# A change to a kernel

A Trainium2 kernel in raw Bass. Each change is traced through the code before it is run; then its result is given, and at the end why.

## The inputs

From the reference program:

~~~python
D_MODEL = 1024
BATCH = 1
SEQ = 512
DEPTH = 2
N_MIXERS = 4
EXPAND = 2
D_INNER = EXPAND * D_MODEL
EPS = 1e-6
SSD_HEAD_DIM = 64
SSD_HEADS = D_INNER // SSD_HEAD_DIM
SSD_GROUPS = 8
SSD_HPG = SSD_HEADS // SSD_GROUPS
SSD_STATE = 128
SSD_CONV = 5
SSD_CHUNK = 128
SSD_CONV_DIM = D_INNER + 2 * SSD_GROUPS * SSD_STATE
SSD_PROJ = D_INNER + SSD_CONV_DIM + 2 * SSD_HEADS
GLA_HEADS = 4
GLA_DK = D_MODEL // 2 // GLA_HEADS
GLA_DV = D_INNER // GLA_HEADS
GLA_RANK = 16
GLA_NORMALIZER = 16.0
GLA_CHUNK = 64
GLA_QK = GLA_HEADS * GLA_DK
GLA_PROJ = 2 * GLA_QK + 2 * D_INNER + 2 * GLA_RANK
HY_ORDER = 2
HY_SHORT = 3
HY_EMB = 33
HY_BANDS = (HY_EMB - 1) // 2
HY_FFN = 64
HY_INNER = 2
HY_FAST_PCT = 0.3
HY_SLOW_PCT = 1.5
HY_TARGET = 1e-2
HY_PROJ = (HY_ORDER + 2) * D_INNER
HY_FILT = 2 * HY_ORDER * D_INNER
ML_HEADS = 4
ML_DH = D_INNER // ML_HEADS
ML_DK = ML_DH // 2
ML_CONV = 5
ML_CHUNK = 64
ML_PROJ = 3 * D_INNER + 4 * ML_HEADS
DEPTH_2 = 1
CONV_CH = D_MODEL // 2
def setup_inputs(seed=0):
    out = dict(first_inputs(seed))
    for name, value in second_inputs(seed + 1).items():
        if name != "x":
            out[name + "_2"] = value
    return out
def setup_inputs(seed=0):
    import zlib
    import numpy as np
    out = dict(_drawn_inputs(seed))
    spreads = {}
    factors = {'ssd_d': 5.594,
     'ssd_gnorm': 3.005,
     'gla_norm': 3.199,
     'gla_b_gate': 8.0,
     'gla_onorm': 6.421,
     'norm_mix_g_2': 6.617,
     'conv_b_2': 4.364,
     'conv_ln_g_2': 7.59,
     'conv_ln_b_2': 8.0,
     'q_norm_g_2': 8.0,
     'kv_norm_g_2': 8.0,
     'norm_xattn_g_2': 8.0,
     'norm_mem_g_2': 8.0,
     'norm_mlp_g_2': 10.12,
     'final_norm_g_2': 7.969}
    for name, (base, spread) in spreads.items():
        noise = np.random.default_rng([zlib.crc32(name.encode()), seed]).standard_normal(out[name].shape)
        drawn = base * np.exp(spread * noise) if base else spread * noise
        out[name] = jnp.asarray(drawn.astype(out[name].dtype))
    for name, factor in factors.items():
        out[name] = (out[name] * factor).astype(out[name].dtype)
    return out
~~~

## The kernel

This version passes the check below. Parts that the changes do not touch are left out, as marked.

~~~python
from concourse import mybir
from contextlib import ExitStack
F32 = mybir.dt.float32
F32R = mybir.dt.float32r
I32 = mybir.dt.int32
ACT = mybir.ActivationFunctionType
ALU = mybir.AluOpType
AX = mybir.AxisListType
P = 128
T = 512
NT = T // P
D = 1024
# ... lines 13 to 16 left out
SG = 8
SH = 32
HPG = SH // SG
HD = 64
GW = SI // SG
GH = 4
# ... lines 23 to 55 left out
def add_units(c, views, tiles, m=P):
    first = len(c.units)
    for v in views:
# ... lines 59 to 62 left out
        c.tiles_before.append(c.tiles_before[-1] + tiles)
# ... lines 64 to 79 left out
def split_hi(c, act, n):
# ... lines 81 to 84 left out
    if n >= WS:
        act.wait_ge(c.tile_done, c.tiles_before[n - WS + 1])
    act.activation(w_view(c, n)[0], raw_view(c, n), ACT.Copy).then_inc(c.w_rounded, 1)
def split_lo(c, dve, n):
# ... lines 89 to 93 left out
    dve.tensor_tensor(lo, raw_view(c, n), hi.bitcast(F32), ALU.subtract).then_inc(c.w_split, 1)
# ... lines 95 to 98 left out
def stream_products(c, pe, n, xh, xl, width=T, ready=None):
# ... lines 100 to 105 left out
    for j in range(cols // rows):
        t = c.tiles_before[n] + j
# ... lines 108 to 115 left out
        last.then_inc(c.tile_done, 1)
# ... lines 117 to 159 left out
def scale_tile(c, act, nx, m, final):
    act.wait_ge(*final)
    act.activation(c.uh[:, m, :], c.h[:, m, :], ACT.Copy, scale=nx.gain(m)).then_inc(c.v_rounded, 1)
def scale_rest(c, dve, nx, m):
    dve.wait_ge(c.v_rounded, nx.v + m + 1)
    dve.scalar_tensor_tensor(out=c.ul[:, m, :], in0=c.h[:, m, :], scalar=nx.gain(m),
                             in1=c.uh[:, m, :].bitcast(F32), op0=ALU.mult, op1=ALU.subtract).then_inc(c.v_rest, 1)
# ... lines 167 to 182 left out
        split_lo(c, dve, n)
    dve.wait_ge(c.rooted, 2 * nx.ones + 2)
    refine_rstd(dve, c.refined, nx.fine, c.rstd, c.newton, c.q[0][:, :], D)
    split_lo(c, dve, nx.n + 3)
# ... lines 187 to 194 stand in the diff
    kview = lambda c0: w_in[:, c0:c0 + P].rearrange("(k p) m -> p k m", p=P)
    X0, B0, C0 = SI, 2 * SI, 2 * SI + SG * P
    NU, NI = SSD_SLOTS, SSD_ROUNDS
    add_units(c, [w_in[:, 3 * SI:3 * SI + 64].rearrange("(k p) m -> p k m", p=P)], 1, 64)
    plan, n = {}, len(c.units)
    for i in range(NI):
        for k in range(NU):
            if (i, k) in SSD_OUT:
                g, half = SSD_OUT[i, k]
                v = w_out[g * GW:(g + 1) * GW, half * 512:half * 512 + 512].rearrange("(k p) m -> p k m", p=P)
                add_units(c, [v], 4)
            elif k in (0, 1) and 0 < i <= SG:
                add_units(c, [kview((i - 1) * GW + k * P)], 1)
            elif k in (2, 3, 5, 6) and i < SG:
# ... lines 209 to 211 left out
            plan[i, k] = n
            n += 1
    return plan
def ssd_stage(nc, c, A, plan, gain):
# ... lines 216 to 220 left out
    c.next_unit = end = first + 1 + len(plan)
    nx = NextNorm(c, gain)
    with ExitStack() as ctx:
        sb = lambda n, s, d=F32: ctx.enter_context(nc.sbuf_tensor("ssd_" + n, s, d))
        c.first_semaphores = []
        sem = stage_semaphores(nc, "ssd_", c.first_semaphores)
        dtc = sb("dt_cols", [P, NT, 64])
        wc = sb("w_cols", [P, NT, 64])
        et = sb("total_cols", [P, NT, 64])
# ... lines 230 to 237 stand in the diff
            pb = lambda n, s, d=F32: pre.enter_context(nc.sbuf_tensor("dt_" + n, s, d))
            xrow, xn = pb("x_rows", [P, NT, D]), pb("x_normed", [P, NT, D])
            prow = pb("param_rows", [P, len(c.ptiles), P])
# ... lines 241 to 257 left out
            dt_tile = c.tiles_before[first]
# ... lines 259 to 305 left out
            def _(pe):
# ... lines 307 to 337 left out
                last.then_inc(c.tile_done, 1)
# ... lines 339 to 348 left out
            def _(act):
# ... lines 350 to 362 left out
                for t in (3,):
                    act.activation(xn[:, t, :], xrow[:, t, :], ACT.Copy, scale=rx[:, t:t + 1]).then_inc(s_xn, 1)
                split_hi(c, act, first)
                act.wait_ge(s_par, 1)
                for k in range(KT):
                    act.wait_ge(s_ut, k + 1)
                    act.activation(c.uh[:, k, :], c.q[k % 4][:, :], ACT.Copy, scale=par[:, gn + k:gn + k + 1])\
# ... lines 370 to 373 left out
                act.wait_ge(c.tile_done, dt_tile + 1)
# ... lines 375 to 381 left out
                for k in range(KT):
                    act.wait_ge(s_ht, k + 1)
                    act.activation(c.h[:, k, :], c.q[k % 4][:, :], ACT.Copy).then_inc(s_h, 1)
# ... lines 385 to 387 left out
            def _(dve):
# ... lines 389 to 396 left out
                for k in range(KT):
                    dve.wait_ge(s_uh, k + 1)
                    dve.scalar_tensor_tensor(out=c.ul[:, k, :], in0=c.q[k % 4][:, :],
                                             scalar=par[:, gn + k:gn + k + 1], in1=c.uh[:, k, :].bitcast(F32),
                                             op0=ALU.mult, op1=ALU.subtract).then_inc(s_ul, 1)
# ... lines 402 to 427 left out
                dve.tensor_scalar(la[:, :], dt[:, :], vec[:, 2:3], -1.0, ALU.mult, ALU.mult).then_inc(s_d1, 1)
                dve.wait_ge(s_d1, 4)
                dve.wait_ge(s_go, 3)
                dve.tensor_tensor_scan(cum[0:32, :], go[0:32, :], la[0:32, :], 0.0, ALU.mult, ALU.add)\
                   .then_inc(s_v, 1)
                dve.tensor_tensor_scan(cum[32:64, ::-1], go[32:64, ::-1], la[32:64, ::-1], 0.0, ALU.mult,
# ... lines 434 to 441 left out
                    dve.tensor_copy(par[h * HD:(h + 1) * HD, a:a + SH // 2],
                                    skips[h * HD:(h + 1) * HD, h:SH:2]).then_inc(s_par, 1)
                fn, mn = at["final_norm"], at["norm_mix_g_2"]
                dve.tensor_tensor(c.both[:, :], par[:, fn:fn + KT], par[:, mn:mn + KT], ALU.mult)\
# ... lines 446 to 453 stand in the diff
        xp = mb("x_pair", [P, NT, 2, P])
        work = mb("work", [P, 3, T])
        xw = mb("xw", [P, 2, 3, GW])
        bt = mb("b_tok", [P, T])
        cbm = mb("cb", [P, 2, T])
        steps = mb("cum_steps", [P, RING, 2, HPG, P])
        mm = mb("m", [P, 2, HPG, P])
        st = mb("state", [P, 3, 2 * GW])
        ex = mb("exp_cum", [P, 4, T])
        y = mb("y", [P, 2, T])
        parts = mb("state_parts", [P, 2 * (T - P)])
        rstd = parts[:, 0:T]
        s_fin = sem("y_complete")
# ... lines 467 to 473 stand in the diff
         s_join, s_decay, s_t2, s_m, s_y, s_con, s_st, s_int, s_ee, s_asm, s_sq, s_nrm,
         s_rs, s_yn, s_yh, s_yl) = (sem(n) for n in (
             "centre_tap", "taps", "conv_done", "gate_done", "transposed", "cb_products",
# ... lines 477 to 480 left out
        G = range(SG)
        CONV = {2: 0, 3: 1, 5: 2, 6: 3}
# ... lines 483 to 485 left out
        for g in range(1, SG):
# ... lines 487 to 490 left out
        def conv_tile(g, j):
            return (2 * g, 2 * g + 1, 2 * SG + g, 3 * SG + g)[j]
# ... lines 493 to 501 left out
        def unit_in(i, k):
            return plan.get((i, k))
        def before(i, k):
            return (i, k - 1) if k else (i - 1, NU - 1)
        def tile_of(i, k):
            return c.tiles_before[plan[i, k]]
        part = Parts()
        @part.sync
        def _(sp):
            def load_steps(j):
                t, g = j % NT, j // NT
                if j >= RING:
                    sp.wait_ge(s_m, j - RING + 1)
# ... lines 515 to 525 left out
            def unit_from(i, k):
                return min(plan[s] for s in plan if s >= (i, k))
            after = {}
            for j in range(RING, NT * SG):
                i, k = (j - RING) // NT + 1, (j - RING) % NT + 3
                after.setdefault(unit_from(i, k) + 4, []).append(j)
            for g in range(1, SG):
                after.setdefault(unit_from(g + 1, 1) + 4, []).append(-g)
            for n in range(first, end + 3):
                if n == first + 5:
                    sp.wait_ge(s_v, 13)
                    for d in range(2):
                        rows = cum[32 * d:32 * (d + 1), :]
# ... lines 539 to 556 left out
        def _(pool):
# ... lines 558 to 575 left out
            for i, k in slots:
                g = i - 1
                if k == 0 and i - 2 in G:
                    complete(i - 2, 1)
                if g not in G:
# ... lines 581 to 585 left out
                if 2 <= k <= 5:
# ... lines 587 to 590 left out
                    if n >= 2:
                        pool.wait_ge(s_m, n - 1)
# ... lines 593 to 595 left out
                        pool.tensor_tensor(ways[d].rearrange("p (h l) -> p h l", h=HPG),
                                           again(cbm[:, d, t * P:(t + 1) * P], HPG),
                                           spread(head(dtc, d, t, g), P), ALU.mult).then_inc(s_t2, 1)
                    pool.wait_ge(s_t2, 3 * n + 2)
                    pool.tensor_tensor(ways[0], ways[0], ways[1], ALU.add).then_inc(s_t2, 1)
                if k < 7:
                    join_steps(i, k)
            c.second_mixer_set_up(pool, [(s_nrm, SG), (s_y, 4 * SG), (s_st, 7 * SG), (s_m, 4 * SG)])
            add_squares(c, pool)
        @part.tensor
        def _(pe):
            def y_intra(g, t):
                pe.wait_ge(s_m, 4 * g + t + 1)
                if t == 0:
                    pe.wait_ge(s_xp, 3 * g + 3)
# ... lines 611 to 616 left out
                last.then_inc(s_y, 1)
            def contributions(g, j):
# ... lines 619 to 623 left out
                if j == 2:
                    pe.wait_ge(s_st, 7 * g + 1)
# ... lines 626 to 631 left out
            def y_inter(g, p, d):
                dst = q[(2, 3, 4, 2)[2 * p + d]]
                if (p, d) == (0, 0):
                    pe.wait_ge(s_st, 7 * g + 7)
# ... lines 636 to 643 left out
                    last = pe.matmul(dst[:, b], st[:, j, a], cmat(g)[:, b], start=True, stop=True)
                last.then_inc(s_int, 1)
            for i, k in slots:
                g, f = i - 1, i - 2
# ... lines 648 to 654 stand in the diff
                if (i, k) == (0, 4):
                    pe.wait_ge(s_v, 13)
                    pe.wait_ge(s_h, KT)
                    for j, src in enumerate((dt, la, cum)):
# ... lines 659 to 662 left out
                if (i, k) == (0, 5):
                    pe.wait_ge(s_v, 15)
                    pe.matmul(q[0][:, 0:NT * 64], c.ones[:, :], flat(lac), start=True, stop=True).then_inc(s_t, 1)
                if k == 1 and f in G:
# ... lines 667 to 669 left out
                    last.then_inc(s_nrm, 1)
                if g not in G:
# ... lines 672 to 703 left out
        @part.scalar
        def _(act):
            act.wait_ge(s_par, 2)
            for i, k in slots:
                g, f = i - 1, i - 2
                pi, pk = before(i, k)
                if (pi, pk) in plan and pk in CONV:
                    cj = CONV[pk]
                    t, ct = tile_of(pi, pk), conv_tile(pi, cj)
                    act.wait_ge(c.tile_done, t + 1)
                    if cj == 2 and pi:
                        act.wait_ge(s_cb, pi)
                    if cj == 3 and pi >= 2:
# ... lines 717 to 722 left out
                if (i, k) == (0, 7):
                    act.wait_ge(s_v, 17)
                    act.activation(cumc[:, :, :], cumc[:, :, :], ACT.Exp).then_inc(s_a, 1)
                    act.activation(flat(et), q[0][:, 0:NT * 64], ACT.Exp).then_inc(s_a, 1)
                if pk in (0, 1) and pi - 1 in G:
                    t = tile_of(pi, pk)
                    act.wait_ge(c.tile_done, t + 1)
                    if pi >= 3:
                        act.wait_ge(s_fin, 6 * (pi - 2))
                    act.activation(zs[:, (pi - 1) % 2, pk, :], bank(c, t)[:, :], ACT.Copy)\
# ... lines 733 to 735 left out
                if pi == NI - 1 and pk in (4, 7):
                    for j in range(4):
                        final = free_value(c, tile_of(pi, pk) + j)
                        scale_tile(c, act, nx, (pk - 4) // 3 * 4 + j, final)
                        square_tile(c, act, (pk - 4) // 3 * 4 + j, final)
                if k in (4, 5) and g in G:
# ... lines 742 to 744 left out
                if k == 1 and g in G:
                    act.wait_ge(s_tx, g + 1)
                    if g:
                        act.wait_ge(s_y, 4 * g)
                    for b in range(2):
                        src = q[b][:, :].rearrange("p (t j m) -> p t j m", t=2, j=2)
                        act.activation(xp[:, 2 * b:2 * b + 2, :, :], src, ACT.Copy).then_inc(s_xp, 1)
                    if g:
                        act.wait_ge(s_con, 3 * g)
                    act.activation(bt[:, :], q[2][:, :], ACT.Copy).then_inc(s_xp, 1)
                if k == 1 and f in G:
                    act.wait_ge(s_fin, 6 * f + 6)
                    act.wait_ge(s_y, 4 * f + 4)
                    for p in range(2):
                        act.activation(squares[:, p, :], y[:, p, :], ACT.Square).then_inc(s_sq, 1)
                if k == 2 and f in G:
                    act.wait_ge(s_nrm, f + 1)
                    act.activation(rstd, q[4][:, :], ACT.Ln, scale=1.0 / GW, bias=c.eps[:, 0:1])\
                       .then_inc(s_rs, 1)
                    act.wait_ge(s_rs, 2 * f + 1)
# ... lines 765 to 773 stand in the diff
                    act.wait_ge(s_v, 16)
                    for d in range(2):
                        for h in range(HPG):
                            col = 32 * d + HPG * pg + h
# ... lines 778 to 784 left out
                if k == 7:
                    if i in G:
                        for j in CONV:
# ... lines 788 to 791 left out
                    if g in G:
# ... lines 793 to 798 left out
        def _(dve):
# ... lines 800 to 802 left out
            def close(i, k, j):
                f, half = SSD_OUT[i, k]
                t, m = tile_of(i, k) + j, half * 4 + j
                dve.wait_ge(c.tile_done, t + 1)
                if f:
                    dve.wait_ge(*free_value(c, tile_of(*SSD_AT[f - 1, half]) + j))
                dve.tensor_tensor(c.h[:, m, :], c.h[:, m, :], bank(c, t)[:, :], ALU.add)\
                   .then_inc(c.bank_free[t % SB], 1)
            def assemble(g, p):
                base = 6 * g + 3 * p
                dve.wait_ge(s_y, 4 * g + 4)
# ... lines 814 to 817 left out
                if g:
                    dve.wait_ge(s_yh, g)
# ... lines 820 to 822 left out
                for d, a in ((0, slice(P, T)), (1, slice(0, T - P))):
                    dve.tensor_tensor(parts[:, d * (T - P):(d + 1) * (T - P)], q[(2, 3, 4, 2)[2 * p + d]][:, a], ex[:, 2 * p + d, a],
                                      ALU.mult)\
                       .then_inc(s_asm, 1)
            for i, k in slots:
                g, f = i - 1, i - 2
                pi, pk = before(i, k)
                if (pi, pk) in plan and pk in CONV:
                    cj = CONV[pk]
                    t, ct = tile_of(pi, pk), conv_tile(pi, cj)
                    dve.wait_ge(s_center, 4 * pi + cj + 1)
                    dst, src = conv_out(pi, cj), bank(c, t)
                    for tp, last in ((0, 0), (1, 0), (3, 0), (4, 1)):
                        o = tp - 2
                        a, b = max(0, -o), T - max(0, o)
# ... lines 838 to 846 left out
                if (i, k) == (0, 5):
                    dve.wait_ge(s_t, 1)
                    dve.tensor_copy(flat(dtc), q[1][:, 0:NT * 64]).then_inc(s_v, 1)
                    dve.tensor_copy(flat(lac), q[2][:, 0:NT * 64]).then_inc(s_v, 1)
                    dve.tensor_copy(flat(at_cols), q[3][:, 0:NT * 64]).then_inc(s_v, 1)
                if (i, k) == (0, 6):
                    dve.wait_ge(s_t, 2)
                    dve.wait_ge(s_v, 16)
                    dve.tensor_tensor(flat(cumc), q[0][:, 0:NT * 64], flat(at_cols), ALU.subtract).then_inc(s_v, 1)
                if (i, k) == (0, 7):
                    dve.wait_ge(s_a, 5)
                    dve.tensor_tensor(flat(wc), flat(dtc), flat(cumc), ALU.mult).then_inc(s_v, 1)
                if (pi, pk) in SSD_OUT:
                    of, half = SSD_OUT[pi, pk]
                    for j in range(1, 4):
                        close(pi, pk, j)
                        if of == SG - 1:
                            scale_rest(c, dve, nx, half * 4 + j - 1)
                    if of == SG - 1:
                        scale_rest(c, dve, nx, half * 4 + 3)
                if (i, k) == (NI - 1, 0):
                    assemble(f, 1)
                if unit_in(i, k) is not None:
                    split_lo(c, dve, unit_in(i, k) + 2)
                    if (i, k) in SSD_OUT:
# ... lines 872 to 878 stand in the diff
                if k == 1 and g in G:
                    if g:
                        dve.wait_ge(s_t2, 12 * g)
                    else:
# ... lines 883 to 900 left out
                if k == 2 and f in G:
# ... lines 902 to 906 left out
                if 2 <= k <= 5 and g in G:
# ... lines 908 to 910 left out
                    if 4 * g + t >= 2:
                        dve.wait_ge(s_y, 4 * g + t - 1)
                    if t < 2 and g:
                        dve.wait_ge(s_nrm, g)
                    dve.tensor_tensor(mm[:, t % 2, :, :].rearrange("p h l -> p (h l)"), work[:, t % 2, :],
                                      steps[:, (4 * g + t) % RING, 0, :, :].rearrange("p h l -> p (h l)"), ALU.mult)\
                       .then_inc(s_m, 1)
                if 3 <= k <= 5 and g in G:
                    j = k - 3
                    dve.wait_ge(s_con, 3 * g + j + 1)
                    if j == 0:
                        if g:
                            dve.wait_ge(s_int, 4 * g)
                        dve.tensor_copy(st[:, 0, :], q[2][:, :]).then_inc(s_st, 1)
                    else:
                        dve.wait_ge(s_st, 7 * g + 3 * j - 2)
                        for d, t in ((0, j), (1, NT - 1 - j)):
                            s4 = lambda e: st[:, e, d * GW:(d + 1) * GW].rearrange("p (h m) -> p h m", h=HPG)
                            dve.tensor_tensor(s4(j), s4(j - 1), spread(head(et, d, t, g), HD), ALU.mult)\
                               .then_inc(s_st, 1)
                        dve.wait_ge(s_st, 7 * g + 3 * j)
                        dve.tensor_tensor(st[:, j, :], st[:, j, :], q[2 + j % 2][:, :], ALU.add)\
                           .then_inc(s_st, 1)
                if k == 7 and g in G:
# ... lines 935 to 939 left out
GLA_OUT.update({(3, 10 + j): (2, j, 1) for j in range(4)})
GLA_OUT.update({(4, 0): (2, 4, 2), (4, 1): (2, 6, 1), (4, 2): (2, 7, 1)})
GLA_Z = {(i, k): j for i in range(GH) for j, k in enumerate((6, 7, 9, 11) if i == 0 else (6, 7, 8, 9))}
def gla_units(c, A):
# ... lines 944 to 947 left out
    plan, n = {}, len(c.units)
    for i in range(GH + 1):
        for k in range(NU):
# ... lines 951 to 960 left out
            plan[i, k] = n
            n += 1
    return plan
def gla_stage(nc, c, A, plan, gain, gains):
# ... lines 965 to 970 left out
    c.next_unit = end = first + 1 + len(plan)
    nx = NextNorm(c, gains, sums=2)
    STEPS = [(0, 0), (1, NT - 1), (0, 1), (1, NT - 2), (0, 2), (1, NT - 3)]
    with ExitStack() as ctx:
        sb = lambda n, s, d=F32: ctx.enter_context(nc.sbuf_tensor("gla_" + n, s, d))
# ... lines 976 to 997 left out
        yh, yl = sb("y_hi", [P, 4, T], F32R), sb("y_lo", [P, 4, T], F32R)
        q = c.q
        (s_zero, s_gate, s_act, s_lg, s_cen, s_small, s_e, s_kc, s_qc, s_g, s_hi, s_lo, s_att, s_kt, s_kth, s_ktl,
         s_am, s_ath, s_atl, s_vt, s_vth, s_vtl, s_con, s_cs, s_st, s_sth, s_stl, s_in, s_sq, s_rs, s_on,
         s_ot, s_y, s_yh, s_yl, s_z) = (sem(n) for n in (
# ... lines 1003 to 1008 left out
        G = range(GH)
        def unit_in(i, k):
            return plan.get((i, k))
        def before(i, k):
            return (i, k - 1) if k else (i - 1, NU - 1)
        def tile_of(i, k):
            return c.tiles_before[plan[i, k]]
# ... lines 1016 to 1018 left out
        def y_cut(f, half):
            if f == GH - 1:
                return ((qh, ql), (kh, kl))[half]
            a = slice(2 * half, 2 * half + 2)
            return yh[:, a, :], yl[:, a, :]
# ... lines 1024 to 1043 left out
        c.second_mixer_set_up, c.load_gate_weights = set_up, load_gate_weights
# ... lines 1045 to 1048 left out
        def _(pe):
# ... lines 1050 to 1068 left out
            for i, k in slots:
                g, f = i, i - 1
                n = unit_in(i, k)
                if n is not None:
                    if (i, k) in GLA_OUT:
                        e = GLA_OUT[i, k][0]
                        stream_products(c, pe, n, lambda j: y_cut(e, j // 2)[0][:, j % 2, :],
                                        lambda j: y_cut(e, j // 2)[1][:, j % 2, :],
                                        ready=lambda j: (s_yl, 2 * e + 1 + j // 2))
                    else:
                        stream_products(c, pe, n, lambda j: c.uh[:, j, :], lambda j: c.ul[:, j, :])
                if k < 2 and f in G:
                    pe.wait_ge(s_on, 4 * f + 4)
                    if k == 1:
                        pe.wait_ge(s_y, 4 * f + 2)
# ... lines 1084 to 1088 left out
                if g not in G:
                    continue
                if k == 0:
                    if g:
                        pe.wait_ge(s_on, 4 * g)
                    else:
                        pe.wait_ge(*free_value(c, c.tiles_before[first]))
# ... lines 1096 to 1111 left out
                if k == 4:
                    pe.wait_ge(s_lo, 4 * g + 4)
                    pe.wait_ge(s_lg, 6 * g + 6)
                    if g:
                        pe.wait_ge(s_y, 4 * g)
# ... lines 1117 to 1145 left out
        def _(act):
# ... lines 1147 to 1151 left out
            def round_y(f, half):
                a = slice(2 * half, 2 * half + 2)
                act.wait_ge(s_y, 4 * f + 2 * half + 2)
                if 0 < f < GH - 1 and not half:
                    act.wait_ge(c.tile_done, c.tiles_before[plan[f, 13] + 1])
                act.activation(y_cut(f, half)[0][:, :, :], zs[:, a, :], ACT.Copy).then_inc(s_yh, 1)
            for n in range(first, first + 2):
                split_hi(c, act, n)
            for i, k in slots:
                g, f = i, i - 1
                pi, pk = before(i, k)
                if unit_in(i, k) is not None:
                    split_hi(c, act, unit_in(i, k) + 2)
                if GLA_OUT.get((pi, pk), (0,))[0] == GH - 1:
                    _, m0, tiles = GLA_OUT[pi, pk]
# ... lines 1167 to 1171 left out
                if k == 0 and f in G:
# ... lines 1173 to 1185 left out
                if k == 1 and g in G:
# ... lines 1187 to 1196 left out
                if k == 2 and g in G:
# ... lines 1198 to 1205 left out
                    act.activation(qh[:, :, :], ep[:, :, :], ACT.Copy).then_inc(s_hi, 1)
                    act.activation(kh[:, :, :], em[:, :, :], ACT.Copy).then_inc(s_hi, 1)
                if i == GH and k in (1, 2):
                    round_y(f, k - 1)
                if 4 <= k <= 7 and g in G:
# ... lines 1211 to 1214 left out
                    act.activation(vh[:, :, j * P:(j + 1) * P], q[4][:, :].rearrange("p (t v) -> p t v", t=NT),
                                   ACT.Copy).then_inc(s_vth, 1)
                if k == 5 and g in G:
                    act.wait_ge(s_kt, g + 1)
                    for d in range(2):
                        act.activation(kh[:, d, :], q[2 + d][:, :], ACT.Copy).then_inc(s_kth, 1)
                    act.wait_ge(s_am, 3 * g + 3)
                    act.activation(ath[:, :], con[:, :], ACT.Copy).then_inc(s_ath, 1)
                if k in (5, 6) and f in G and i < GH:
                    round_y(f, k - 5)
                if 8 <= k <= 13 and g in G:
# ... lines 1226 to 1229 left out
                    if m:
                        act.wait_ge(s_st, m)
                    act.activation(con[:, :], q[4][:, :], ACT.Copy, scale=dif[:, d, t:t + 1]).then_inc(s_cs, 1)
                    act.wait_ge(s_st, m + 1)
# ... lines 1234 to 1236 left out
                    act.activation(sth[:, d, :], st[:, d, :], ACT.Copy, scale=mid[:, d, nt:nt + 1])\
# ... lines 1238 to 1252 left out
        def _(dve):
            def rest_y(f, half):
                a = slice(2 * half, 2 * half + 2)
                dve.wait_ge(s_yh, 2 * f + half + 1)
                hi, lo = y_cut(f, half)
                dve.tensor_tensor(lo[:, :, :], zs[:, a, :], hi[:, :, :].bitcast(F32), ALU.subtract)\
                   .then_inc(s_yl, 1)
            for n in range(first, first + 2):
                split_lo(c, dve, n)
            t = c.tiles_before[first]
            dve.wait_ge(c.tile_done, t + 1)
            dve.tensor_tensor(glt[:, :], bank(c, t)[0:32, :], c.rstd[0:32, :], ALU.mult)\
               .then_inc(c.bank_free[t % SB], 1)
            for i, k in slots:
                g, f = i, i - 1
                pi, pk = before(i, k)
                if (pi, pk) in plan and (pi, pk) not in GLA_OUT:
                    t = tile_of(pi, pk)
                    dve.wait_ge(c.tile_done, t + 1)
                    inc = (c.bank_free[t % SB], 1)
                    if pk == 0:
# ... lines 1274 to 1277 left out
                    elif pk == 1:
# ... lines 1279 to 1281 left out
                    elif pk < 6:
                        if pk > 2 or pi:
                            dve.wait_ge(s_vt, 4 * pi + pk - 2)
                        dve.tensor_tensor(vf[:, :], bank(c, t)[:, :], c.rstd, ALU.mult).then_inc(*inc)
                    else:
                        j = GLA_Z[pi, pk]
                        if j == 0 and pi:
                            dve.wait_ge(s_yh, 2 * pi)
                            dve.wait_ge(s_yl, 2 * pi)
                        dve.tensor_tensor(zs[:, j, :], bank(c, t)[:, :], c.rstd, ALU.mult).then_inc(*inc)
                if (pi, pk) in GLA_OUT:
                    e, m0, tiles = GLA_OUT[pi, pk]
                    for m in range(m0, m0 + tiles):
                        t = out_tile(e, m)
                        dve.wait_ge(c.tile_done, t + 1)
# ... lines 1297 to 1306 left out
                if k == 0 and f in G:
# ... lines 1308 to 1313 left out
                if k in (1, 2) and f in G:
                    dve.wait_ge(s_ot, 2 * f + k)
                    dve.wait_ge(s_z, f + 1)
                    for j in (2 * k - 2, 2 * k - 1):
                        col = at["gla_onorm"] + j
                        dve.scalar_tensor_tensor(out=zs[:, j, :], in0=q[2 + j % 2][:, :],
                                                 scalar=par[:, col:col + 1], in1=zs[:, j, :], op0=ALU.mult,
                                                 op1=ALU.mult).then_inc(s_y, 1)
                if k == 1 and g in G:
# ... lines 1323 to 1326 left out
                    for d in range(2):
# ... lines 1328 to 1331 left out
                        dve.tensor_tensor(lg[:, d, :], lg[:, d, :], em[:, d, :], ALU.subtract).then_inc(s_lg, 1)
# ... lines 1333 to 1345 left out
                    dve.tensor_tensor(dif[:, :, :], tot[:, :, :], mid[:, :, :], ALU.subtract).then_inc(s_cen, 1)
                    for d in range(2):
                        for u in range(2):
                            a = slice(u * T // 2, (u + 1) * T // 2)
                            dve.tensor_tensor(
                                lg[:, d, a].rearrange("p (t l) -> p t l", t=2),
                                lg[:, d, a].rearrange("p (t l) -> p t l", t=2),
                                spread(mid[:, d, 2 * u:2 * u + 2], P), ALU.subtract).then_inc(s_cen, 1)
                if k == 2 and g in G:
# ... lines 1355 to 1360 left out
                if k == 3 and g in G:
                    dve.wait_ge(s_hi, 2 * g + 2)
                    for d in range(2):
                        dve.tensor_tensor(ql[:, d, :], ep[:, d, :], qh[:, d, :].bitcast(F32), ALU.subtract)\
                           .then_inc(s_lo, 1)
                        dve.tensor_tensor(kl[:, d, :], em[:, d, :], kh[:, d, :].bitcast(F32), ALU.subtract)\
# ... lines 1367 to 1369 left out
                if 4 <= k <= 7 and g in G:
# ... lines 1371 to 1373 left out
                    dve.tensor_tensor(vl[:, :, a], q[4][:, :].rearrange("p (t v) -> p t v", t=NT),
                                      vh[:, :, a].bitcast(F32), ALU.subtract).then_inc(s_vtl, 1)
                if k == 5 and g in G:
                    dve.wait_ge(s_kth, 2 * g + 2)
                    for d in range(2):
                        dve.tensor_tensor(kl[:, d, :], q[2 + d][:, :], kh[:, d, :].bitcast(F32), ALU.subtract)\
# ... lines 1380 to 1396 left out
                if 8 <= k <= 13 and g in G:
# ... lines 1398 to 1401 left out
                    if j < 2:
                        dve.tensor_copy(st[:, d, :], con[:, :]).then_inc(s_st, 1)
                    else:
                        dve.scalar_tensor_tensor(out=st[:, d, :], in0=st[:, d, :], scalar=tot[:, d, t:t + 1],
                                                 in1=con[:, :], op0=ALU.mult, op1=ALU.add).then_inc(s_st, 1)
                    nt = t + 1 if d == 0 else t - 1
                    dve.wait_ge(s_sth, m + 1)
                    dve.wait_ge(s_st, m + 1)
# ... lines 1410 to 1428 left out
QN, QR = 64, 32
# ... lines 1430 to 1474 left out
def mix_project_stage(nc, c, A, cqh, cql, ckh, ckl, tbl, ks, z):
    par, at, q = c.par, c.at, c.q
    fine = c.refinements
    with ExitStack() as pre:
# ... lines 1479 to 1503 left out
        def _(sp):
            sp.wait_ge(c.tile_done, c.tiles_before[n0 - 3])
# ... lines 1506 to 1542 left out
        def _(act):
            for n in range(n0, n0 + 2):
                split_hi(c, act, n)
            for k in range(N + 1):
# ... lines 1547 to 1552 left out
                if k in (5, 7):
# ... lines 1554 to 1560 left out
                    if e == 0:
                        act.activation(cqh[:, :, :], lat[:, 0:3, :], ACT.Copy).then_inc(s_lh, 1)
                    else:
                        act.activation(ckh[:, :, :], lat[:, 3:5, :], ACT.Copy).then_inc(s_lh, 1)
# ... lines 1565 to 1569 left out
                if k == 8:
                    act.wait_ge(s_j, 1)
                    act.activation(ks[64:P, 0, :], q[2][64:P, :], ACT.Copy).then_inc(s_kh, 1)
# ... lines 1573 to 1577 left out
        def _(dve):
# ... lines 1579 to 1581 left out
            for k in range(N + 1):
                t = tile(k - 1) if k else None
                if 1 <= k <= 5:
                    dve.wait_ge(c.tile_done, t + 1)
# ... lines 1586 to 1628 left out
                if k == 6:
# ... lines 1630 to 1632 left out
                    dve.wait_ge(c.tile_done, t + 1)
# ... lines 1634 to 1642 left out
                if k >= 7:
                    e = (k - 7) // 2
                    dve.wait_ge(c.tile_done, t + 1)
# ... lines 1646 to 1664 left out
def mix_attention_stage(nc, c, A, cqh, cql, ckh, ckl, tbl, ks, z, gates, acc):
# ... lines 1666 to 1668 left out
    with ExitStack() as ctx:
        sb = lambda n, s, d=F32: ctx.enter_context(nc.sbuf_tensor("att_" + n, s, d))
# ... lines 1671 to 1712 left out
        def _(pe):
            def values_of(j):
# ... lines 1715 to 1717 left out
                for b in range(2):
# ... lines 1719 to 1725 left out
                    last.then_inc(c.tile_done, 1)
# ... lines 1727 to 1787 left out
        def _(act):
            def key_copy(h):
                t = tile(key(h))
                act.wait_ge(c.tile_done, t + 1)
# ... lines 1792 to 1795 left out
            def value_copies(j):
                for b in range(2):
                    t = tile(values(j)) + b
                    act.wait_ge(c.tile_done, t + 1)
# ... lines 1800 to 1802 left out
            def products(i):
                for e in range(2 * i, min(2 * i + 2, CW)):
# ... lines 1805 to 1810 left out
                    else:
                        if e > 2:
                            act.wait_ge(s_add, e - 2)
                        act.activation(prod[:, e % 2, :], src, ACT.Copy, scale=w).then_inc(s_prod, 1)
# ... lines 1815 to 1829 left out
            for h in range(MH):
# ... lines 1831 to 1843 left out
                for r in range(3):
# ... lines 1845 to 1848 left out
                    act.activation(pt[:, a:b], q[r][:, 0:b - a], ACT.Copy).then_inc(s_pt, 1)
# ... lines 1850 to 1855 left out
            act.wait_ge(c.tile_done, tile(gate(2 * MH - 1)) + 1)
            for m in range(CT):
                act.wait_ge(s_ot, m + 1)
                act.activation(c.uh[:, m, :], q[m][:, :], ACT.Copy).then_inc(s_oh, 1)
            sigmoids(GATES_LAST)
        @part.vector
        def _(dve):
# ... lines 1863 to 1881 left out
            def query_turned(h):
                t = tile(query(h))
                dve.wait_ge(c.tile_done, t + 1)
# ... lines 1885 to 1888 left out
            def gate_scaled(i):
                t = tile(gate(i))
                dve.wait_ge(c.tile_done, t + 1)
# ... lines 1892 to 1943 left out
def merge_stage(nc, c, A, gates, acc, memh, meml, first_gain, gain):
    par, at, q = c.par, c.at, c.q
    with ExitStack() as ctx:
        sb = lambda n, s, d=F32: ctx.enter_context(nc.sbuf_tensor("merge_" + n, s, d))
# ... lines 1948 to 2009 left out
        def _(act):
# ... lines 2011 to 2013 left out
            for k in range(N + 1):
# ... lines 2015 to 2026 left out
                if k == 2:
                    for m in range(CT):
# ... lines 2029 to 2033 left out
                        act.activation(c.uh[:, CT + m, :], acc[:, m, :], ACT.Copy).then_inc(s_chi, 1)
# ... lines 2035 to 2058 left out
                if 5 <= k <= 8:
                    for m in (2 * (k - 5), 2 * (k - 5) + 1):
                        act.wait_ge(s_add, m + 1)
                        act.activation(mh[:, m, :], gates[:, m, :], ACT.Copy).then_inc(s_hi, 1)
# ... lines 2063 to 2072 left out
        def _(dve):
            for n in range(n0, n0 + 2):
                split_lo(c, dve, n)
            for k in range(N + 1):
# ... lines 2077 to 2084 left out
                if 1 <= k <= 8:
                    for j in range(2):
                        t = tile(k - 1) + j
                        m = (k - 1) % 4 * 2 + j
                        dve.wait_ge(c.tile_done, t + 1)
# ... lines 2090 to 2102 left out
                if k == 2:
                    for m in range(CT):
                        dve.wait_ge(s_chi, m + 1)
                        dve.tensor_tensor(c.ul[:, CT + m, :], acc[:, m, :], c.uh[:, CT + m, :].bitcast(F32),
                                          ALU.subtract).then_inc(s_clo, 1)
                if 5 <= k <= 8:
                    for m in (2 * (k - 5), 2 * (k - 5) + 1):
                        dve.wait_ge(s_hi, m + 1)
                        dve.tensor_tensor(ml[:, m, :], gates[:, m, :], mh[:, m, :].bitcast(F32),
                                          ALU.subtract).then_inc(s_lo, 1)
# ... lines 2113 to 2118 left out
                if k in (13, 14):
                    for m in range(4 * (k - 13), 4 * (k - 13) + 4):
                        g = at["norm_mem_g_2"] + m
                        dve.wait_ge(s_mhi, m + 1)
                        dve.scalar_tensor_tensor(out=meml[:, m, :], in0=q[m % 4][:, 0:MEM],
                                                 scalar=par[:, g:g + 1], in1=memh[:, m, :].bitcast(F32),
                                                 op0=ALU.mult, op1=ALU.subtract).then_inc(s_mlo, 1)
                if k > 8:
                    t, m = tile(k - 1), k - 9
                    dve.wait_ge(c.tile_done, t + 1)
# ... lines 2129 to 2134 left out
def mix_and_cross_stages(nc, c, A, first_gain, cross_gain, mlp_gain):
    with ExitStack() as outer:
        ob = lambda n, s, d=F32: outer.enter_context(nc.sbuf_tensor("mix_" + n, s, d))
        gates = ob("gates", [P, 16, T])
        with ExitStack() as mid:
            mb = lambda n, s, d=F32: mid.enter_context(nc.sbuf_tensor("mix_" + n, s, d))
# ... lines 2141 to 2155 left out
def cross_stage(nc, c, A, memh, meml, gain):
# ... lines 2157 to 2159 left out
    with ExitStack() as ctx:
        sb = lambda n, s, d=F32: ctx.enter_context(nc.sbuf_tensor("x_" + n, s, d))
# ... lines 2162 to 2186 left out
        def _(pe):
# ... lines 2188 to 2225 left out
            def part(j, heads):
# ... lines 2227 to 2236 left out
                if heads[-1] == XH - 1:
                    last.then_inc(c.tile_done, 1)
# ... lines 2239 to 2278 left out
        def _(act):
            def key_copy(h):
                t = tile(key[h])
                act.wait_ge(c.tile_done, t + 1)
                act.activation(kf[:, h, :], bank(c, t)[:, 0:MEM], ACT.Copy).then_inc(c.bank_free[t % SB], 1)
            def value_copy(h):
                t = tile(value[h])
                act.wait_ge(c.tile_done, t + 1)
                if h >= 2:
                    act.wait_ge(s_vt, h - 1)
                act.activation(vt[:, h % 2, :], bank(c, t)[:, 0:MEM], ACT.Copy).then_inc(c.bank_free[t % SB], 1)
# ... lines 2290 to 2298 left out
            def first_pt(h):
# ... lines 2300 to 2302 left out
                act.activation(pt[:, 0, :], q[2][:, :], ACT.Copy).then_inc(s_pth, 1)
            def rounded(h):
                act.wait_ge(s_pv, h + 1)
                act.activation(oh[:, h, :], q[4][:, :], ACT.Copy).then_inc(s_oh, 1)
# ... lines 2307 to 2345 left out
        def _(dve):
            def query_scaled(h):
                t = tile(query[h])
                dve.wait_ge(c.tile_done, t + 1)
# ... lines 2350 to 2415 left out
            for k in range(1, 5):
                split_lo(c, dve, out + k + 2)
                for j in range(2):
                    m = 2 * (k - 1) + j
                    t = tile(out) + m
                    dve.wait_ge(c.tile_done, t + 1)
# ... lines 2422 to 2428 left out
def mlp_stage(nc, c, A, out, gain):
# ... lines 2430 to 2433 left out
    with ExitStack() as ctx:
        sb = lambda n, s, d=F32: ctx.enter_context(nc.sbuf_tensor("mlp_" + n, s, d))
# ... lines 2436 to 2492 left out
        def _(act):
            for n in range(n0, n0 + 2):
                split_hi(c, act, n)
            for k in range(N + 1):
                if k < N:
                    split_hi(c, act, n0 + k + 2)
                if k and (k - 1) // KT % 2 == 0:
# ... lines 2500 to 2507 left out
                    if m == 0 and r:
                        act.wait_ge(c.tile_done, tile(2 * KT * r))
                    act.activation(ah[:, m, :], sq[:, m % 2, :], ACT.Copy).then_inc(s_hi, 1)
                if k > LAST:
                    square_tile(c, act, k - 1 - LAST, free_value(c, tile(k - 1)))
                if k == LAST + 5:
                    act.wait_ge(s_tp, NT)
                    for t in range(NT):
                        act.activation(rows[:, t, 0:T], c.q[t][:, :], ACT.Copy).then_inc(s_half, 1)
# ... lines 2517 to 2523 left out
            for t in range(NT):
                act.activation(rows[:, t, T:D], c.q[t][:, :], ACT.Copy, scale=rt[:, t:t + 1]).then_inc(s_right, 1)
# ... lines 2526 to 2529 left out
        def _(dve):
            for n in range(n0, n0 + 2):
                split_lo(c, dve, n)
            for k in range(N + 1):
                if k and (k - 1) // KT % 2 == 0:
# ... lines 2535 to 2537 left out
                    dve.wait_ge(c.tile_done, t + 1)
# ... lines 2539 to 2547 left out
                elif k:
# ... lines 2549 to 2551 left out
                    dve.wait_ge(c.tile_done, t + 1)
# ... lines 2553 to 2568 left out
def build(nc, A, out):
    c = Ctx()
    c.units, c.tiles_before, c.loaded, c.next_unit, c.arrived = [], [0], 0, 0, [0] * RAW
    c.hi_next, c.lo_next = 0, 0
    with ExitStack() as ctx:
        sb = lambda n, s, d=F32: ctx.enter_context(nc.sbuf_tensor(n, s, d))
        sem = lambda n: ctx.enter_context(nc.semaphore(n))
# ... lines 2576 to 2578 left out
        c.w_rounded, c.w_split, c.tile_done = sem("weights_rounded"), sem("weights_split"), sem("tile_done")
# ... lines 2580 to 2594 left out
        c.both = sb("first_and_mix_gains", [P, KT])
# ... lines 2596 to 2641 left out
        both = lambda k: c.both[:, k:k + 1]
# ... lines 2643 to 2709 left out
def rope_rows():
    import numpy as np
    half = QR // 2
# ... lines 2713 to 2742 left out
~~~

## The check

Each version is built for the chip and then run in the instruction-level simulator with its race detector on. The run must end, and the outputs must be finite and agree with the reference within bounds. A version can fail by a data race, a semaphore race, a deadlock, NaN or inf, wrong values, a read of memory that it has not written, or a refusal by the build. The simulator fills memory that was never written with NaN and refuses most reads of bytes that still belong to an earlier tile.

## Change 1, to the kernel above

~~~diff
--- before.py
+++ after.py
@@ -187,8 +187,9 @@
 SSD_SLOTS = 8
 RING = 6
 SSD_ROUNDS = SG + 2
-SSD_AT = {(g, half): (g + 2, 4 + 3 * half) for g in range(SG) for half in range(2)}
-SSD_AT[SG - 2, 1] = (SG + 1, 0)
+SSD_AT = {(g, half): (g + 3, 4 + 3 * half) for g in range(SG - 3) for half in range(2)}
+SSD_AT.update({(SG - 3, 0): (SG, 2), (SG - 3, 1): (SG, 5), (SG - 2, 0): (SG + 1, 0), (SG - 2, 1): (SG + 1, 2),
+               (SG - 1, 0): (SG + 1, 4), (SG - 1, 1): (SG + 1, 7)})
 SSD_OUT = {at: unit for unit, at in SSD_AT.items()}
 def ssd_units(c, A):
     w_in, w_out = A["ssd_w_in"][0], A["ssd_w_out"][0]
@@ -230,8 +231,10 @@
         at_cols = sb("cum_at_cols", [P, NT, 64])
         cum_rows = nc.dram_tensor("ssd_cum_rows", (NT, SG, 2, HPG, P), F32, kind="Internal").ap()
         cum_pairs = nc.dram_tensor("ssd_cum_pairs", (2, SG, 2, 2, T), F32, kind="Internal").ap()
-        dt, la, cum = sb("dt", [64, T]), sb("la", [64, T]), sb("cum", [64, T])
-        lac, cumc = sb("la_cols", [P, NT, 64]), sb("cum_cols", [P, NT, 64])
+        early = ctx.enter_context(ExitStack())
+        eb = lambda n, s: early.enter_context(nc.sbuf_tensor("ssd_" + n, s, F32))
+        dt, la, cum = eb("dt", [64, T]), eb("la", [64, T]), eb("cum", [64, T])
+        lac, cumc = eb("la_cols", [P, NT, 64]), eb("cum_cols", [P, NT, 64])
         s_v, s_a, s_t = sem("dt_dve"), sem("dt_act"), sem("dt_t")
         flat = lambda b: b[:, :, :].rearrange("p t h -> p (t h)")
         with ExitStack() as pre:
@@ -446,8 +449,10 @@
                    .then_inc(s_par, 1)
                 for n in (first + 3, first + 4):
                     split_lo(c, dve, n)
+        early.close()
         main = ctx.enter_context(ExitStack())
         mb = lambda n, s, d=F32: main.enter_context(nc.sbuf_tensor("ssd_" + n, s, d))
+        y_later = [mb("y_hi_odd", [P, 2, T], F32R), mb("y_lo_odd", [P, 2, T], F32R)]
         xt = mb("x", [P, 2, 2, T])
         bct = mb("bc", [P, 3, T])
         zs = mb("z", [P, 2, 2, T])
@@ -467,7 +472,7 @@
         s_cw = sem("cum_rows_written")
         s_bl = [sem(f"cum_steps_loaded{r}") for r in range(RING)]
         s_el = sem("exp_cum_loaded")
-        yh, yl = mb("y_hi", [P, 2, T], F32R), mb("y_lo", [P, 2, T], F32R)
+        yhs, yls = [mb("y_hi", [P, 2, T], F32R), y_later[0]], [mb("y_lo", [P, 2, T], F32R), y_later[1]]
         squares = mm[:, :, :, :].rearrange("p t h l -> p t (h l)")
         q = c.q
         (s_center, s_tap, s_silu, s_zsilu, s_tx, s_cb, s_xp, s_xw, s_cbm, s_cut,
@@ -648,7 +653,9 @@
                 n = unit_in(i, k)
                 if n is not None:
                     if (i, k) in SSD_OUT:
-                        pe.wait_ge(s_yl, SSD_OUT[i, k][0] + 1)
+                        of = SSD_OUT[i, k][0]
+                        pe.wait_ge(s_yl, of + 1)
+                        yh, yl = yhs[of % 2], yls[of % 2]
                         stream_products(c, pe, n, lambda j: yh[:, j, :], lambda j: yl[:, j, :])
                     else:
                         stream_products(c, pe, n, lambda j: c.uh[:, j, :], lambda j: c.ul[:, j, :])
@@ -765,9 +772,9 @@
                     act.activation(rstd, rstd, ACT.Exp, scale=-0.5).then_inc(s_rs, 1)
                 if k == 3 and f in G:
                     act.wait_ge(s_yn, 2 * f + 2)
-                    if f:
-                        act.wait_ge(c.tile_done, c.tiles_before[plan[SSD_AT[f - 1, 1]] + 1])
-                    act.activation(yh[:, :, :], y[:, :, :], ACT.Copy).then_inc(s_yh, 1)
+                    if f >= 2:
+                        act.wait_ge(c.tile_done, c.tiles_before[plan[SSD_AT[f - 2, 1]] + 1])
+                    act.activation(yhs[f % 2][:, :, :], y[:, :, :], ACT.Copy).then_inc(s_yh, 1)
                 for pg, t in CUT.get((i, k), ()):
                     r = (4 * pg + t) % RING
                     act.wait_ge(s_bl[r], 16 * ((4 * pg + t) // RING + 1))
@@ -872,7 +879,7 @@
                         close(i, k, 0)
                 if k == 3 and f in G:
                     dve.wait_ge(s_yh, f + 1)
-                    dve.tensor_tensor(yl[:, :, :], y[:, :, :], yh[:, :, :].bitcast(F32), ALU.subtract)\
+                    dve.tensor_tensor(yls[f % 2][:, :, :], y[:, :, :], yhs[f % 2][:, :, :].bitcast(F32), ALU.subtract)\
                        .then_inc(s_yl, 1)
                 if k == 0 and f in G and i < NI - 1:
                     assemble(f, 1)
~~~

### Trace

1. Hunks in order.
 - `SSD_AT`: groups 0–4 move to round g+3, slots 4 and 7. Group 5 goes to (8,2) and (8,5), group 6 to (9,0) and (9,2), group 7 stays at (9,4) and (9,7).
 - `early`: dt, la, cum, lac and cumc move to their own stack.
 - `early.close()`: frees them before `main`; `y_later` takes two `[P, 2, T]` F32R buffers.
 - `yhs`, `yls`: two-element lists replace yh and yl.
 - PE: selects the buffer by `of % 2`.
 - ACT: the guard is now f-2 and it writes `yhs[f % 2]`.
 - DVE: writes `yls[f % 2]`.

2. Space reuse. The early buffers take 3 × 2048 + 2 × 1024 = 8192 bytes per partition, and `y_later` takes 2 × 4096 = 8192. Are they overwritten while still live? The first odd write is f = 1 at slot (3,3).
 - PE reads dt, la and cum at (0,4) and lac at (0,5). DVE waits `s_t` 1 and 2 after those reads.
 - cumc is last read at (0,7), by the DVE instruction that makes wc.
 - ACT at (3,3) waits `s_yn`, far downstream of DVE's round 0 work. The DMA of cum rows feeds the step loads, which ACT waits for through `s_bl`; the lines between are left out.
 
 Nothing visible breaks here.

3. Do yh and yl have the right owner? For f = 2 at (4,3), ACT waits for SSD_AT[0,1] = (3,7), an earlier slot. For f = 5 at (7,3) it waits for (6,7); for f = 6 at (8,3), (7,7); for f = 7 at (9,3), (8,5). The cuts of f = 0 and 1 are first writes to their buffers. DVE's yl write waits `s_yh` f+1, which follows the same guard on ACT. PE waits `s_yl` of+1: group 5 is cut at (7,3) and used at (8,2), group 6 at (8,3) and (9,0), group 7 at (9,3) and (9,4). The double buffer closes.

4. Is the sum into c.h ordered? `close` waits `free_value` of SSD_AT[f-1, half], always in an earlier slot: half 0 runs (7,4), (8,2), (9,0), (9,4), and half 1 runs (7,7), (8,5), (9,2), (9,7). The final scaling tests `pi == NI - 1 and pk in (4, 7)`, which still names only group 7. That closes.

5. Does the plan hold the new slots? In `ssd_units` the SSD_OUT test comes first, so (8,2), (8,5) and (9,2) become four-tile output units. Before the change, slots 2, 3, 5 and 6 held units only for i < 8, and the output units stood at slots 4, 7 and (9,0).

6. Which consumers identify a unit by its slot? ACT and DVE both test `if (pi, pk) in plan and pk in CONV`, with `CONV = {2: 0, 3: 1, 5: 2, 6: 3}`. Neither test excludes SSD_OUT, and neither was changed. The z test `pk in (0, 1) and pi - 1 in G` rejects pi = 9, so (9,0) is safe. The convolution test accepts (8,2), (8,5) and (9,2).

7. Slot (8,3), with (pi, pk) = (8,2), cj = 0, ct = conv_tile(8,0) = 16, a valid tile number of another channel group. ACT waits `c.tile_done` t+1, where t is tile 0 of output unit (5,0), and enters the centre-tap branch; its activation is in lines left out. DVE waits `s_center` 4*8 + 0 + 1 = 33, then takes `dst, src = conv_out(pi, cj), bank(c, t)` and loops over four taps. An output product is thus treated as a projection tile.

8. Is that second reading ordered against reuse of the bank? DVE at slot (8,2) already ran `close(8, 2, 0)`, which waits tile_done t+1, reads bank(c, t) and increments `c.bank_free[t % SB]`. That increment hands the bank to PE. The stage uses q[0] to q[4], one 2 KiB bank each, so of the 8 PSUM banks at most three remain for `SB`. The next owner of the bank is therefore at latest tile t+3, in the same four-tile unit. PE needs only the count raised by `close` to start it.

9. PE may therefore refill bank t % SB with a later tile of (8,2) while DVE, in slot (8,3), reads the same bank for its taps. The semaphore PE needs was raised before those reads, and nothing printed makes PE wait for them. ACT's centre tap is in the same position. It and DVE's close are both released by the same tile_done value and, so far as printed, unordered; the Trainium skill's PSUM page says that two engines touching one bank and quadrant collide, reads against reads included. In the passing kernel the convolution was the tile's only consumer and `s_center` ordered ACT before DVE.

10. What follows if execution continues? `s_center` runs four per round, as `4 * pi + cj + 1` shows, so rounds 0–7 give 32. (8,2) would raise it to 33 and (8,5) to 34. At (8,6), DVE waits 4*8 + 2 + 1 = 35, because slots 3 and 6 of round 8 hold no unit. The next increment would come from (9,2), handled by ACT at (9,3).

11. Can ACT reach (9,3)? At (9,1), f = 7, it executes `act.wait_ge(s_fin, 6 * f + 6)`, value 48. That count is y completion for group 7, and it needs `assemble(7, 1)`, which DVE runs at (9,0), after its blocked (8,6). ACT waits on DVE and DVE on ACT: a hang, provided the left-out centre-tap lines raise the semaphore once per tile as the wait formula implies.

12. Remaining places. The sync loop's `unit_from` takes the next planned unit, so absent slots such as (2,4) map to (2,5), and the largest shift stays below `end`; for j = 11 the load waits `s_m` 6, produced at (2,3). No fault there. The operands of the new yh and yl instructions are SBUF tensors with shapes and types unchanged.

13. Weighing. The buffers and the summation order hold. The fault is that output units now sit in slots 2 and 5, where ACT and DVE still apply the convolution. It is met first at (8,3), as reads of a PSUM bank already released to PE and shared unordered between ACT and DVE. The hang at (8,6) comes three slots later. The forecast is a data race, with deadlock the main alternative should the detector not report the bank accesses first.

Verdict before the run: it fails with a data race (chance of passing: 3 in 100).

### Result

The version failed with a data race.

~~~text
PsumBankConflict: PSUM bank conflict (core 0): DVE READ(stream2) and the earlier Activation READ(stream2) both use PSUM bank 2, partitions 0-31, and nothing orders them: the earlier instruction is Activation instruction #523 and engine DVE is only synchronized with Activation instructions through #520.
Prior Instruction I-11136 : ACT Activation wait:S[ssd_assembled]>=42 out=[dt.float32@ssd_x_set:[[2048, 128], [1, 512]]] in=[dt.float32@stream2_set:[[512, 128], [1, 512]], dt.float32@params_set+184:[[528, 128], [1, 1]], dt.float32@params_set+88:[[528, 128], [1, 1]], 0] func=ActivationFunctionType.Identity  update:S[ssd_centre_tap]++1
Current Instruction I-14077 : DVE TensorTensor wait:S[bank_free2]>=26 out=[dt.float32@h_set:[[4096, 128], [1, 512]]] in=[dt.float32@h_set:[[4096, 128], [1, 512]], dt.float32@stream2_set:[[512, 128], [1, 512]]] op=AluOpType.add  update:S[bank_free2]++1
~~~

## Trying a fix

Step 9 found this: ACT's centre tap, instruction #523 raising `ssd_centre_tap`, and DVE's add into `h` in `close` share stream bank 2, and DVE is synchronized with ACT only through #520. Both convolution tests must reject `SSD_OUT` slots, which also covers (8,5) and (9,2).

~~~diff
--- before.py
+++ after.py
@@ -715,5 +715,5 @@
                 g, f = i - 1, i - 2
                 pi, pk = before(i, k)
-                if (pi, pk) in plan and pk in CONV:
+                if (pi, pk) in plan and pk in CONV and (pi, pk) not in SSD_OUT:
                     cj = CONV[pk]
                     t, ct = tile_of(pi, pk), conv_tile(pi, cj)
@@ -835,5 +835,5 @@
                 g, f = i - 1, i - 2
                 pi, pk = before(i, k)
-                if (pi, pk) in plan and pk in CONV:
+                if (pi, pk) in plan and pk in CONV and (pi, pk) not in SSD_OUT:
                     cj = CONV[pk]
                     t, ct = tile_of(pi, pk), conv_tile(pi, cj)
~~~

Output tiles keep `close` as their only reader, and `s_center` stops at 32 with its last wait at 32, so the hang of steps 10 and 11 goes too. No space or semaphore is added. The remaining risk is a left-out line that identifies units by slot in rounds 8 and 9, or a load order that the first fault hid. The printed waits of those rounds close, so a pass is likely. Chance of passing: 84 in 100.

The patched version failed with a data race.

~~~text
RaceCondition: Single-core race (core 0)
WRITE(ssd_y_hi_odd) without proper synchronization with prior op WRITE(gla_w_gates) which is Pool instruction #193, but this WRITE is only synchronized with Pool instructions through #192.
Prior Instruction I-1201 :  PL Memset wait:S[ssd_m_parts]>=32 out=[dt.float32@gla_w_gates_set:[[1024, 32], [1, 1024]]] mode=Const constant=0  update:S[gla_gl_zero]++1
Current Instruction I-11163 : ACT Activation wait:S[tile_done]>=97 out=[dt.float32r@ssd_y_hi_odd_set:[[1024, 128], [1, 1024]]] in=[dt.float32@ssd_y_set:[[1024, 128], [1, 1024]], 0, 1, 0] func=ActivationFunctionType.Copy  update:S[ssd_y_rounded]++1
~~~

### A second try, on top of the first

The first fault is gone: the run reaches the last cut, and a fault that the first one hid now shows. ACT's wait for `tile_done` 97 is group 7's, on (8,5); it writes `yhs[1]`, that is `ssd_y_hi_odd`. Pool's memset of `gla_w_gates`, from `second_mixer_set_up`, waits for `ssd_m_parts` 32, which DVE reaches at (8,5), and nothing orders the two writes. The `y_later` line put these buffers on the 8192 bytes freed by `early`, which the set-up could take as dead. Waiting for group 7's products could stall the later squares. Giving `y_later` to even groups returns group 7 to the old `y_hi` and `y_lo`. Group 6 is read until (9,2), after `s_nrm` reaches 8 at (9,1), so Pool must also wait for that unit's tiles.

~~~diff
--- before.py
+++ after.py
@@ -473,5 +473,5 @@
         s_bl = [sem(f"cum_steps_loaded{r}") for r in range(RING)]
         s_el = sem("exp_cum_loaded")
-        yhs, yls = [mb("y_hi", [P, 2, T], F32R), y_later[0]], [mb("y_lo", [P, 2, T], F32R), y_later[1]]
+        yhs, yls = [y_later[0], mb("y_hi", [P, 2, T], F32R)], [y_later[1], mb("y_lo", [P, 2, T], F32R)]
         squares = mm[:, :, :, :].rearrange("p t h l -> p t (h l)")
         q = c.q
@@ -606,5 +606,6 @@
                 if k < 7:
                     join_steps(i, k)
-            c.second_mixer_set_up(pool, [(s_nrm, SG), (s_y, 4 * SG), (s_st, 7 * SG), (s_m, 4 * SG)])
+            c.second_mixer_set_up(pool, [(c.tile_done, c.tiles_before[plan[SSD_AT[SG - 2, 1]] + 1]),
+                                         (s_nrm, SG), (s_y, 4 * SG), (s_st, 7 * SG), (s_m, 4 * SG)])
             add_squares(c, pool)
         @part.tensor
~~~

Pool's memset now follows the last product of group 6, the last user of `y_later`, while group 7 stands where the passing kernel had it. No address or space total changes. The early bytes are first reused at (2,3) instead of (3,3), still behind `s_yn`, which needs group 0's whole chain. Unit (9,2) needs nothing printed that Pool makes after the set-up. A left-out gate load or a further overlap with the second mixer remains the risk. Chance of passing: 80 in 100.

The patched version passed the check.

The run confirms both repairs together, in the simulator and not on a chip. The patch cures both faults; it gives up the overlap of Pool's set-up with group 6's last products. The swap and the added wait were not tried apart. That waiting for group 7 "could stall the later squares" is a guess at left-out lines. That the set-up writes into the bytes of `ssd_y_hi_odd` is shown by the second message; that these are the bytes `early` freed is inferred from the order of allocation in the code. The odd names in `y_later` now hold even groups.

## Why change 1 failed

The Trainium skill's PSUM page decides the first fault: two engines on one bank and quadrant collide, reads against reads included. A chip overlapping them raises an error and can return wrong data. Before the change no output unit stood in `CONV`'s slots, and `s_center` ordered DVE after ACT.

The second rule is that reused SBUF bytes need every later owner's write ordered after the last use by the present one. Before the change `early`'s bytes were dead long before Pool's set-up.

The trace in hindsight. The forecast was right. Steps 6 and 9 decided it. Step 9's other pair, PE refilling the bank under the tap reads, is not named in a message and was not run alone. The hang of steps 10 and 11 recounts correctly (34 increments against a wait of 35) but was not run; the patched version lacks it, since the output slots no longer reach that wait. Steps 7 and 11 rested on left-out centre-tap lines; the first message confirms the activation and its increment of one.

Step 13's claim that the buffers hold was wrong for the odd pair, as the second run shows. Step 2 looked only at the earlier owner of the bytes, and step 3 only at the order between the groups. Neither looked at `second_mixer_set_up`, the later owner.

To carry over. When a schedule table moves units into other slots, check every consumer that recognises a unit's kind by its slot. A second consumer on another engine can then read the same PSUM bank with nothing to order it. When a buffer takes over freed bytes, check the next owner of those bytes as well as the previous one.
